# A change to a kernel

A Trainium2 kernel in raw Bass. Each change is traced through the code before it is run; then its result is given, and at the end why.

## The inputs

From the reference program:

~~~python
D_MODEL = 1024
BATCH = 1
SEQ = 256
DEPTH = 1
MIX_W = D_MODEL
HEAD_DIM = 64
ATTN_W = MIX_W // 2
N_ATTN_HEADS = ATTN_W // HEAD_DIM
N_KV_HEADS = 2
KV_W = N_KV_HEADS * HEAD_DIM
WINDOW = 128
BLOCK = 128
RET_W = MIX_W - ATTN_W
N_RET_HEADS = 4
RET_HEAD_DIM = RET_W // N_RET_HEADS
RET_CHUNK = 128
IN_W = ATTN_W + 2 * KV_W + 4 * RET_W
D_FF = 2816
CONV_WIDTH = 3
RMS_EPS = 1e-6
GN_EPS = 1e-6
MASK_VALUE = -1e30
CHUNK = 64
N_HEADS_A = 4
HEAD_DIM_A = 64
WIDTH_A = N_HEADS_A * 2 * HEAD_DIM_A
Q_BLOCK = 128
N_HEADS_B = 8
HEAD_DIM_B = 64
WIDTH_B = N_HEADS_B * HEAD_DIM_B
N_PREV_CHUNKS = 8
REL_CLIP = 128
IN_COLS = 3 * WIDTH_A + 3 * WIDTH_B + 2 * D_MODEL
N_EXPERTS = 32
TOP_K = 4
D_FF_2 = 1024
SWIGLU_ALPHA = 1.702
SWIGLU_LIMIT = 7.0
EXPERT_BLOCK = 128
DEEPNORM_ALPHA = (2 * DEPTH) ** 0.25
DEEPNORM_BETA = (8 * DEPTH) ** -0.25
LN_EPS = 1e-5
_drawn_inputs = setup_inputs
def setup_inputs(seed=0):
    out = dict(first_inputs(seed))
    for name, value in second_inputs(seed + 1).items():
        if name != "x":
            out[name + "_2"] = value
    return out
def setup_inputs(seed=0):
    import zlib
    import numpy as np
    out = dict(_drawn_inputs(seed))
    spreads = {}
    factors = {'mix_post_norm': 2.766,
     'ffn_pre_norm': 2.836,
     'conv_b': 5.997,
     'ffn_post_norm': 4.146,
     'b_gate_2': 8.0,
     'lambda_q1_2': 8.0,
     'lambda_k1_2': 8.0,
     'lambda_q2_2': 64.0,
     'lambda_k2_2': 52.688,
     'subln_w_2': 7.486,
     'rel_bias_2': 8.0,
     'w_branch_b_2': 2.949,
     'ln1_b_2': 2.677,
     'b_router_2': 19.418,
     'b_exp_in_2': 26.366,
     'b_exp_out_2': 8.0,
     'ln2_b_2': 2.85}
    for name, (base, spread) in spreads.items():
        noise = np.random.default_rng([zlib.crc32(name.encode()), seed]).standard_normal(out[name].shape)
        drawn = base * np.exp(spread * noise) if base else spread * noise
        out[name] = __import__('jax').numpy.asarray(drawn.astype(out[name].dtype))
    for name, factor in factors.items():
        out[name] = (out[name] * factor).astype(out[name].dtype)
    return out
~~~

## The kernel

This version passes the check below. Parts that the changes do not touch are left out, as marked.

~~~python
from contextlib import ExitStack
import numpy as np
import concourse.bass as bass
from concourse import mybir
F32 = mybir.dt.float32
BF16 = mybir.dt.bfloat16
I32 = mybir.dt.int32
U32 = mybir.dt.uint32
F32R = mybir.dt.float32r
ALU = mybir.AluOpType
ACT = mybir.ActivationFunctionType
AX = mybir.AxisListType
P = 128
D = 1024
SEQ = 256
T = SEQ // P
KD = D // P
HEAD = 64
RET_HEADS, RET_DIM = 4, 128
F_UP = 2816
NF = F_UP // P
E = 32
FE = 1024
XS = 32
# ... lines 25 to 32 left out
HALF = 512
KEYS = P + 2 * P
NEG = -1e30
RMS_EPS, GN_EPS, LN_EPS = 1e-6, 1e-6, 1e-5
ALPHA = 2.0 ** 0.25
LAM_INIT = 0.8 - 0.6
ALIBI_HEADS, BAND_HEADS = 4, 8
# ... lines 40 to 42 left out
IDENT, AEYE, FLIP, TRI, ONES, IOTA, OWN, EXPI, RANKS = 0, 128, 256, 384, 512, 640, 736, 769, 801
STAY = 833
MASK1, DECAY, ROTQ, ROTK = 0, KEYS, KEYS + 4 * KEYS, KEYS + 4 * KEYS + 512
TAB1 = KEYS + 4 * KEYS + 1024
TAP0, TAP1, PRE1, PRE2, BGATE, TAP2, CBIAS = 0, 44, 88, 96, 104, 120, 164
NCOL = 208
def tables():
    i, j = np.arange(P)[:, None], np.arange(P)[None, :]
    stay = np.zeros((P, STAY), np.float32)
# ... lines 52 to 69 left out
        at = DECAY + h * KEYS
# ... lines 71 to 78 left out
        for at, s in ((ROTQ, 1.0), (ROTK, RET_DIM ** -0.5)):
            t1[:, at + 256 * t:at + 256 * t + P] = s * np.cos(turn)
            t1[:, at + 256 * t + P:at + 256 * t + 256] = s * sign * np.sin(turn)
    alibi = np.zeros((P, ALIBI_HEADS, KEYS), np.float32)
# ... lines 83 to 87 left out
    return {"tab_stay": stay, "tab_mix1": t1, "tab_alibi": alibi}
EVENTS = """
x_in tab_stay_in tab1_in cols_in small_in router_in tab2_in rows_in rows_out toep_in toep_ps toep_ready ln12_in bias_in
# ... lines 91 to 101 stand in the diff
h1_ready final_ready out_done
own_ready picks_ready gather_ps xT_ready order_ready
gu_part gu_early g_ready u_ready gu_ready sig_ready a_ready aT_ps aT_ready source_ready back_ps back_ready y_part y_early y_ready combined
""".split()
def program(nc, ins, out):
    x_dram = ins["x"].rearrange("b (t p) d -> p (b t) d", p=P)
    out_dram = out.rearrange("b (t p) d -> p (b t) d", p=P)
    with ExitStack() as ctx:
# ... lines 110 to 113 left out
        FF_PLACE = 2048
        M2_PLACE = 20224
        W2 = 3
# ... lines 117 to 124 stand in the diff
        big_mem = ctx.enter_context(nc.sbuf_tensor("big_mem", [P, KD * 2 * FE + KD * D], F32))
        late = ctx.enter_context(nc.sbuf_tensor("late", [P, T * D], F32))
# ... lines 127 to 143 left out
        cols8 = [v.rearrange("p (k n) -> p k n", k=KD) for v in slot]
        rows4 = [v.rearrange("p (k n) -> p k n", k=4) for v in slot]
# ... lines 146 to 156 stand in the diff
            ("gateT", (16, SEQ)), ("oD", (T, HALF)), ("oaT", (4, SEQ)), ("obT", (4, SEQ)),
            ("junk", (T, P)), ("alibi", (ALIBI_HEADS, KEYS)), ("toep", (BAND_HEADS, SEQ))])
        assert sum(int(np.prod(v.shape[1:])) for v in m2.values()) <= M2_PLACE
        m2["tmp"] = m2["score"][:, 0, 0:2 * SEQ].rearrange("p (a n) -> p a n", a=2)
        at = sum(int(np.prod(m2[n].shape[1:])) for n in ("score", "turned", "qaT", "kaT", "va", "qbT", "kbT", "vb", "gateT"))
        toep_flipped = big_mem[:, at:at + BAND_HEADS * SEQ].rearrange("p (h k) -> p h k", h=BAND_HEADS)
# ... lines 163 to 167 left out
        hT_lo, = splits(("hT_lo", F32R, KD, SEQ))
        hT = sb("hT", KD, SEQ)
        mergedT = late[:].rearrange("p (k n) -> p k n", k=KD)
        h1 = late[:].rearrange("p (t d) -> p t d", t=T)
# ... lines 172 to 175 left out
        bc = sb("bc", 4, D)
        stay = sb("stay", STAY)
        stage = sb("stage", 2, P)
        cols = sb("cols", NCOL)
# ... lines 180 to 185 left out
        stat = sb("stat", 64)
        bn = sb("bn", 32)
# ... lines 188 to 194 left out
        gate = sb("gate", T, E + 1)
# ... lines 196 to 207 left out
        ident = stay[:, IDENT:IDENT + P]
# ... lines 209 to 211 left out
        ps = ctx.enter_context(nc.psum_tensor("ps", [P, 8, 512], F32))
        block = ctx.enter_context(nc.Block())
        def both(banks):
            return ps[:, banks:banks + 2, :].rearrange("p a b -> p (a b)")
        UP = 8
        def uses(n):
            return len([i for i in range(n % 3, n + 1, 3) if i != UP])
# ... lines 219 to 231 stand in the diff
            eng.wait_ge(s[f"slot{n % 3}_in"], 16 * uses(n))
        def w_cols(name, c0, n):
# ... lines 234 to 241 left out
        def _(sp):
            def load(n, src):
# ... lines 244 to 246 left out
                dst = kind[n % 3][:, :src.shape[1], :src.shape[2]]
# ... lines 248 to 277 left out
            with sp.Fori(1, NF // 2) as j:
                for u in range(2):
                    for g in range(2):
                        sp.wait_ge(s[f"lo{2 * u + g}"], j)
                        load_up(j, u, g)
            for c in range(6):
                if 9 + c == UP + 3:
                    sp.wait_ge(s["lo2"], NF // 2)
                load(9 + c, w_rows("w_down", 4 * c, min(4, NF - 4 * c)))
# ... lines 287 to 293 stand in the diff
            load(26, w_rows("w_branch_b_2", 0, 4))
            for n in range(2):
# ... lines 296 to 302 left out
            for part in range(3):
                sp.dma_start(moe["bias"][E * part:E * (part + 1), 0:2 * FE], ins["b_exp_in_2"][0]).then_inc(s["bias_in"], 16)
            sp.dma_start(moe["bias"][0:E, 2 * FE:], ins["b_exp_out_2"][0]).then_inc(s["bias_in"], 16)
            sp.wait_ge(s["counts_ready"], 1)
            done = sp.alloc_register("sp_done")
            sp.reg_mov(done, 0)
            sp.wait_ge(s["order_ready"], 1)
            with sp.Fori(1, E) as e:
                before = sp.value_load(order[0:1, bass.ds(e - 1, 1)], min_val=0, max_val=E - 1)
# ... lines 312 to 327 left out
        def _(pool):
            pool.wait_ge(s["rows_in"], 16)
            nc.gpsimd.tensor_copy(rows[0:BAND_HEADS, 0:PAD], rows[0:BAND_HEADS, PAD:PAD + 1].broadcast_to([BAND_HEADS, PAD])).then_inc(s["rows_ready"], 1)
# ... lines 331 to 337 stand in the diff
            nc.gpsimd.memset(moe["bias"], 0.0).then_inc(s["bias_zeroed"], 1)
            nc.gpsimd.memset(moe["gateT"], 0.0).then_inc(s["gateT_zeroed"], 1)
        @block.tensor
# ... lines 341 to 348 stand in the diff
                    for t in range(T):
                        last = nc.tensor.transpose(ps[:, k // 2, 256 * (k % 2) + P * t:256 * (k % 2) + P * (t + 1)],
                                                   src[:, t, P * k:P * (k + 1)], ident)
                    if k % 2:
# ... lines 353 to 358 stand in the diff
                for c in range(4):
# ... lines 360 to 364 left out
            def proj_tok(n, bank, waits):
# ... lines 366 to 466 left out
            for r in range(2):
                b = 4 + 2 * r
                pe.wait_ge(s["pv_out"], 3 + r)
                for m in range(2):
                    hd = 2 * r + m
# ... lines 472 to 474 left out
            for r in range(2):
                b = 4 + 2 * r
                pe.wait_ge(s["decay_ready"], r + 1)
                for m in range(2):
                    hd = 2 * r + m
                    v = [m1["vr"][:, t, P * hd:P * (hd + 1)] for t in range(T)]
                    w = m1["inner"][:, hd, :]
                    mm(ps[:, b, P * m:P * (m + 1)], w[:, 0:P], v[0], start=True, stop=True)
# ... lines 483 to 511 stand in the diff
                    for g in range(2):
# ... lines 513 to 547 stand in the diff
            def split_tok(n, bank, waits):
                pe.wait_ge(s["proj_act"], waits)
                for i in range(4):
                    p = 4 * (n - 15) + i
                    pe.wait_ge(s["m2_lo"], p + 1)
                    for z in range(2):
                        k = 2 * i + z
                        for t in range(T):
                            tok = slice(P * t, P * (t + 1))
                            mm(ps[:, bank + t, :], hT2_hi[:, k, tok], split_piece(w2_hi, p)[:, z, :], start=(k == 0), stop=False)
# ... lines 558 to 568 stand in the diff
            split_T(18, 2, 17)
# ... lines 570 to 606 left out
            for n in range(2):
                landed(pe, 27 + n)
                for t in range(T):
# ... lines 610 to 612 left out
                    if n == 1:
# ... lines 614 to 620 stand in the diff
                    last = mm(ps[:, 4, E * t:E * (t + 1)], hT[:, k, P * t:P * (t + 1)], router[:, k, :], start=(k == 0), stop=(k == KD - 1))
# ... lines 622 to 652 left out
            def gu(blocks, landed_all, tokens_all):
                def each(at, m, stationary, weights, start, stop):
                    w = D * m // P
                    bank = 4 + at // XS
# ... lines 657 to 676 left out
            def turn_a(at, m):
                w = D * m // P
                for c in range(w // P):
                    place = ps[:, 5, P * c:P * (c + 1)] if m > XS else ps[:, 4 + at // XS, SEQ + P * c:SEQ + P * (c + 1)]
# ... lines 681 to 783 left out
        def _(act):
            run = nc.scalar.activation
# ... lines 786 to 788 left out
            act.dma_start(stay[:], ins["tab_stay"]).then_inc(s["tab_stay_in"], 16)
            nc.scalar.preload_act_table(ACT.Sqrt)
            roots = [0]
            def root(place):
                roots[0] += 1
                act.wait_ge(s["square_ready"], roots[0])
                run(place, place, ACT.Sqrt).then_inc(s["root_ready"], 1)
            def norm_roots():
                for t in range(T):
                    root(bn[:, 16 * t + 13:16 * t + 14])
            def squares(src, n):
                for t in range(T):
# ... lines 801 to 814 stand in the diff
            def exps(u):
# ... lines 816 to 869 left out
            for t in range(T):
                act.wait_ge(s["proj_ps"], 10 + t)
                run(m1["gate"][:, t, :], ps[:, t, :], ACT.Silu).then_inc(s["proj_act"], 1)
            attend(4, 0, 4)
            copied(12, m1["qrT"].rearrange("p a b -> p (a b)"), both(2))
            attend(5, 0, 4)
# ... lines 876 to 904 stand in the diff
                for g in range(2):
                    f = 2 * j + u + NF * g
# ... lines 907 to 909 left out
            def gelu(j, u):
                act.wait_ge(s[f"conv{u}"], j + 2)
                run(ff["gelu"][:, u, :], ff["conv"][:, u, 0, :], ACT.Gelu_apprx_tanh).then_inc(s[f"gelu{u}"], 1)
            def y_high(j, u):
                act.wait_ge(s[f"y{u}"], j + 2)
                run(y_hi[:, bass.ds(2 * j + u, 1), :].rearrange("p a b -> p (a b)"), ff["y"][:, u, :], ACT.Copy).then_inc(s[f"y{u}_hi"], 1)
            def high_down(k):
                b = k % 4
                if b == 0:
                    landed(act, 9 + k // 4)
                act.wait_ge(s[f"step{b}"], NF // 2 + k // 4)
                run(w_hi[:, b, :], rows4[(9 + k // 4) % 3][:, b, :], ACT.Copy).then_inc(s[f"hi{b}"], 1)
# ... lines 922 to 932 left out
            nc.scalar.preload_act_table(ACT.Gelu_apprx_tanh)
# ... lines 934 to 965 stand in the diff
                high(p + 3)
                if n >= 17:
                    exps(n - 13)
                if n not in BY_ROWS:
                    act.wait_ge(s["m2_step"], p + 2)
                    copy(0, ps[:, bank, :]).then_inc(s["proj_act"], 1)
                high(p + 4)
                high(p + 5)
                act.wait_ge(s["m2_step"], p + 4)
                if n in BY_ROWS:
                    copy(0, ps[:, bank, :]).then_inc(s["proj_act"], 1)
                copy(1, ps[:, bank + 1, :]).then_inc(s["proj_act"], 1)
# ... lines 978 to 1008 left out
            for i in range(2):
                for g in range(2):
                    c = KD * g + 4 * i
                    v = m2["gateT"][:, c:c + 4, :].rearrange("p a b -> p (a b)")
# ... lines 1013 to 1019 stand in the diff
                run(gate[:, t, 0:E], lg[:, t, :], ACT.Exp, bias=ssum[:, t:t + 1]).then_inc(s["own_act"], 1)
            act.wait_ge(s["gateT_zeroed"], 1)
            act.wait_ge(s["gateT_ps"], 1)
            run(moe["gateT"][0:E, :], ps[0:E, 6, 0:SEQ], ACT.Copy).then_inc(s["gateT_ready"], 1)
            def part(name, at, m):
                return moe[name][:, KD * at:KD * at + D * m // P]
            def sigmoid(index, at, m):
                act.wait_ge(s["g_ready"], index + 1)
                run(part("sig", at, m), part("g", at, m), ACT.Sigmoid, scale=1.702).then_inc(s["sig_ready"], 1)
            def tokens_in(lo, hi, n):
                act.wait_ge(s["gather_ps"], n)
                run(moe["xT"][:, lo:hi, :].rearrange("p k m -> p (k m)"), ps[:, 7, 0:(hi - lo) * SLOTS], ACT.Copy).then_inc(s["xT_ready"], 1)
# ... lines 1032 to 1082 left out
        def _(dve):
            v = nc.vector
            chain = ctx.enter_context(nc.semaphore("dve_chain"))
            links, powers = [0], [0]
            def link(ins_):
# ... lines 1088 to 1094 stand in the diff
                    if scale is None:
# ... lines 1096 to 1110 stand in the diff
                dve.wait_ge(s["root_ready"], powers[0])
                link(v.reciprocal(dst, dst))
            def rms_h(n, sq):
                dve.wait_ge(s["sq_done"], sq)
                r = stat[:, 2 * n:2 * n + 2]
                power(r, r, 1.0 / D, RMS_EPS)
                for t in range(T):
                    last = v.tensor_scalar(h[:, t, :], x[:, t, :], stat[:, 2 * n + t:2 * n + t + 1], None, ALU.mult)
                last.then_inc(s["h_ready"], 1)
            def squared(place, scale, eps):
                powers[0] += 1
                v.tensor_scalar(place, place, scale, eps, ALU.mult, ALU.add).then_inc(s["square_ready"], 1)
                return powers[0]
# ... lines 1124 to 1141 stand in the diff
                    st = bn[:, 16 * t:16 * t + 12].rearrange("p (a c) -> p a c", a=2)
                    for a in range(2):
                        last = v.bn_stats(st[:, a, :], src(t)[:, HALF * a:HALF * (a + 1)])
                    link(last)
                    link(v.bn_aggr(mv[t], bn[:, 16 * t:16 * t + 12]))
                    taken[t] = squared(mv[t][:, 1:2], 1.0, LN_EPS)
                def scaled(t, place):
                    inverted(mv[t][:, 1:2], taken[t])
# ... lines 1150 to 1163 stand in the diff
                    if t and between is not None:
                        shifted(0, place).then_inc(ready, 1)
                    moments(t)
                    scaled(t, place)
                    if t or between is None:
                        shifted(t, place).then_inc(ready, 1)
            def softmax(u):
# ... lines 1171 to 1178 left out
                else:
                    hd = 2 * (u - 8)
                    v.scalar_tensor_tensor(sc[:, :, 0:P], raw[:, :, 0:P], HEAD ** -0.5, m2["toep"][:, hd:hd + 2, P:SEQ], ALU.mult, ALU.add)
                    link(v.scalar_tensor_tensor(sc[:, :, P:KEYS], raw[:, :, P:KEYS], HEAD ** -0.5, m2["toep"][:, hd:hd + 2, :], ALU.mult, ALU.add))
# ... lines 1183 to 1224 left out
            v.tensor_copy(m1["kva"], both(2)[:, 0:3 * SEQ]).then_inc(s["kva_ready"], 1)
            dve.wait_ge(s["tab1_in"], 16)
            dve.wait_ge(s["small_in"], 16 * 11)
            def rotate(raw, rot, at, need):
                dve.wait_ge(s["proj_act"], need)
                for t in range(T):
                    pair = lambda b: b[:, t, :].rearrange("p (h d z) -> p h d z", h=RET_HEADS, z=2)
# ... lines 1232 to 1237 left out
                        last = v.tensor_tensor(pair(m1["swap"])[:, :, :, z], pair(raw)[:, :, :, 1 - z],
                                               sin[:, :, z].unsqueeze(1).broadcast_to([P, RET_HEADS, RET_DIM // 2]), ALU.mult)
                    link(last)
                    last = v.tensor_tensor(rot[:, t, :], rot[:, t, :], m1["swap"][:, t, :], ALU.add)
# ... lines 1242 to 1252 left out
                v.tensor_tensor(m1["inner"][:, 2 * r:2 * r + 2, :], ps[:, b:b + 2, 0:KEYS], dec[:, 2 * r:2 * r + 2, :], ALU.mult).then_inc(s["decay_ready"], 1)
            dve.wait_ge(s["proj_act"], 10)
            mvs, taken = [stat[:, 16 + 8 * r:24 + 8 * r] for r in range(2)], []
# ... lines 1256 to 1265 left out
            for r in range(2):
                b, mv = 4 + 2 * r, mvs[r]
                inverted(mv[:, 1:8:2], taken[r])
                for i in range(4):
                    t, m = i // 2, i % 2
                    last = v.tensor_scalar(m1["ret"][:, t, P * (2 * r + m):P * (2 * r + m + 1)], ps[:, b, P * i:P * (i + 1)],
                                           mv[:, 2 * i:2 * i + 1], mv[:, 2 * i + 1:2 * i + 2], ALU.subtract, ALU.mult)
# ... lines 1273 to 1285 stand in the diff
                dve.sem_inc(s[f"y{u}_lo"], 1)
            fchain = ctx.enter_context(nc.semaphore("first_tap"))
            def low_down(k):
                b = k % 4
                dve.wait_ge(s[f"hi{b}"], NF // 2 + k // 4 + 1)
                v.tensor_tensor(w_lo[:, b, :], rows4[(9 + k // 4) % 3][:, b, :], w_hi[:, b, :].bitcast(F32), ALU.subtract).then_inc(s[f"lo{b}"], 1)
# ... lines 1292 to 1306 left out
            def y_low(j, u):
                place = lambda parts: parts[:, bass.ds(2 * j + u, 1), :].rearrange("p a b -> p (a b)")
                dve.wait_ge(s[f"y{u}_hi"], j + 1)
                v.tensor_tensor(place(y_lo), ff["y"][:, u, :], place(y_hi).bitcast(F32), ALU.subtract).then_inc(s[f"y{u}_lo"], 1)
            def dve_up(j, split_next):
# ... lines 1312 to 1317 left out
                taps(j, 1)
# ... lines 1319 to 1335 stand in the diff
            last.then_inc(s["own_dve"], 1)
            v.tensor_scalar(subw[:], subw[:], 1.0 - LAM_INIT, None, ALU.mult)
# ... lines 1338 to 1340 left out
            dve.wait_ge(s["tab2_in"], 16)
            dve.wait_ge(s["toep_ready"], 1)
# ... lines 1343 to 1347 left out
            for m in range(KD):
# ... lines 1349 to 1352 left out
                v.tensor_tensor(mergedT[:, m, :], mergedT[:, m, :], m2["tmp"][:, m % 2, :], ALU.add).then_inc(s["merged_ready"], 1)
            dve.wait_ge(s["ln12_in"], 64)
            def mixed_in(t):
# ... lines 1356 to 1362 stand in the diff
                    r = slice(E, 2 * E) if n == 0 else slice(2 * E, 3 * E)
# ... lines 1364 to 1366 left out
                    v.tensor_tensor(rest, rest, bias_parts[r, :], ALU.subtract).then_inc(s["bias_split"], 1)
# ... lines 1368 to 1425 left out
            def swiglu(index, at, m):
                w = D * m // P
                g, u, sig, a = (moe[z][:, KD * at:KD * at + w] for z in ("g", "u", "sig", "a"))
                bank = 4 + at // XS
# ... lines 1430 to 1528 left out
    arrays, ins = {}, {}
# ... lines 1530 to 1532 left out
        ins[name] = nc.dram_tensor("in_" + name, a.shape, F32, kind="ExternalInput").ap()
# ... lines 1534 to 1537 left out
~~~

## The check

Each version is built for the chip and then run in the instruction-level simulator with its race detector on. The run must end, and the outputs must be finite and agree with the reference within bounds. A version can fail by a data race, a semaphore race, a deadlock, NaN or inf, wrong values, a read of memory that it has not written, or a refusal by the build. The simulator fills memory that was never written with NaN and refuses most reads of bytes that still belong to an earlier tile.

## Change 1, to the kernel above

~~~diff
--- before.py
+++ after.py
@@ -91,11 +91,12 @@
 slot0_in slot1_in slot2_in up0_in up1_in
 own_act own_dve square_ready root_ready
 sq_done h_ready cols_ps cols_ready hT_ps hT_act hT_dve
+h_tile tile_ps tile_hi ffn_ps
 proj_ps proj_act kva_ready
 scores_ps biased exps_done probs_ready turn_ps turn_ev pv_ps pv_out
 rot_ready inner_ps decay_ready ret_ps ret_ready
 mixed_ps post_ready
-hi0 hi1 hi2 hi3 lo0 lo1 lo2 lo3 step0 step1 step2 step3 hT_hi hT_lo y0_hi y1_hi y0_lo y1_lo m2_hi m2_lo m2_step oD_ready
+hi0 hi1 hi2 hi3 lo0 lo1 lo2 lo3 step0 step1 step2 step3 hT_lo y0_hi y1_hi y0_lo y1_lo m2_hi m2_lo m2_step oD_ready
 aff0 aff1 conv0 conv1 gelu0 gelu1 y0 y1
 slot_used gates_ready branch_ps merged_ready out_ps
 rows_ready logits_ps sel_ready gates_done gateT_ps gateT_ready rank_ps counts_ready bias_zeroed bias_split gateT_zeroed
@@ -117,8 +118,8 @@
         def splits(*places):
             with ExitStack() as early:
                 return [early.enter_context(nc.sbuf_tensor(name, [P, *shape], dt)) for name, dt, *shape in places]
-        y_hi, y_lo, _, hT_hi, w_hi, w_lo = splits(
-            ("y_hi", F32R, NF, SEQ), ("y_lo", F32R, NF, SEQ), ("ff_place", F32, FF_PLACE),
+        y_hi, y_lo, early_piece, hT_hi, w_hi, w_lo = splits(
+            ("y_hi", F32R, NF, SEQ), ("y_lo", F32R, NF, SEQ), ("early_piece", F32R, 2, FF_PLACE // 2),
             ("hT_hi", F32R, KD, SEQ), ("w_hi", F32R, 4, D), ("w_lo", F32R, 4, D))
         _, w2_hi, w2_lo, hT2_hi = splits(
             ("m2_place", F32, M2_PLACE), ("w2_hi", F32R, W2, D), ("w2_lo", F32R, W2, D), ("hT2_hi", F32R, KD, SEQ))
@@ -146,11 +147,13 @@
         up_slot = [slot[2][:, 2048 * u:2048 * (u + 1)].rearrange("p (k g n) -> p k g n", k=KD, g=2) for u in range(2)]
         win = big_mem[:, 0:KD * 2 * FE].rearrange("p (k n) -> p k n", k=KD)
         wout = big_mem[:, KD * 2 * FE:].rearrange("p (k n) -> p k n", k=KD)
+        W_PLACE = 2 * NF * SEQ + FF_PLACE + KD * SEQ
+        GATE_END = 8 * KEYS + 4 * SEQ + 3 * SEQ + 8 * SEQ + T * HALF + KD * SEQ + T * HALF + RET_HEADS * KEYS + T * HALF
         attn = [("score", (2, 2 * KEYS)), ("turned", (2, 2 * KEYS))]
         m1 = carve(big_mem, attn + [
-            ("qT", (4, SEQ)), ("kva", (3 * SEQ,)), ("qraw", (T, HALF)), ("kraw", (T, HALF)), ("swap", (T, HALF)),
-            ("qrot", (T, HALF)), ("krot", (T, HALF)), ("qrT", (4, SEQ)), ("krT", (4, SEQ)), ("vr", (T, HALF)),
-            ("gate", (T, HALF)), ("inner", (RET_HEADS, KEYS)), ("ret", (T, HALF)), ("catT", (KD, SEQ)), ("tab", (TAB1,))])
+            ("qT", (4, SEQ)), ("kva", (3 * SEQ,)), ("qrT", (4, SEQ)), ("krT", (4, SEQ)), ("vr", (T, HALF)),
+            ("catT", (KD, SEQ)), ("ret", (T, HALF)), ("inner", (RET_HEADS, KEYS)), ("gate", (T, HALF)), ("spare", (W_PLACE - GATE_END,)),
+            ("qraw", (T, HALF)), ("kraw", (T, HALF)), ("swap", (T, HALF)), ("qrot", (T, HALF)), ("krot", (T, HALF)), ("tab", (TAB1,))])
         ff = carve(big_mem, [("splits", (2 * NF * SEQ,)), ("conv", (2, 2, SEQ)), ("gelu", (2, SEQ)), ("y", (2, SEQ))])
         m2 = carve(big_mem, attn + [
             ("qaT", (4, SEQ)), ("kaT", (4, SEQ)), ("va", (T, HALF)), ("qbT", (4, SEQ)), ("kbT", (4, SEQ)), ("vb", (T, HALF)),
@@ -219,13 +222,18 @@
         used = dict(enumerate([("proj_ps", c) for c in (2, 3, 5, 7, 9, 11)] + [("slot_used", 1), ("mixed_ps", 2), ("lo3", NF // 2)]
                               + [("lo3", NF // 2 + c) for c in range(1, 6)] + [("lo1", NF // 2 + 6)]
                               + [("m2_lo", 4 * c) for c in range(1, 11)] + [("branch_ps", KD)] * 2 + [("slot_used", 2)]))
+        first_piece = {w2_hi.name: early_piece[:, 0, :], w2_lo.name: early_piece[:, 1, :]}
+        PER_BANK = (4, 2)
+        def place1(t, k):
+            bank, at = (4 + k // 4, k % 4) if t == 0 else ((6, 7, 0, 1)[k // 2], k % 2)
+            return ps[:, bank, P * at:P * (at + 1)]
         def quarter(parts, b):
             return parts[:, b, :].rearrange("p (k n) -> p k n", k=KD)
         def piece(p):
             n, i = 15 + p // 4, p % 4
             return cols8[n % 3][:, 2 * i:2 * i + 2, :] if n in BY_ROWS else cols8[n % 3][:, :, P * i:P * (i + 1)]
         def split_piece(parts, p):
-            v = parts[:, p % W2, :]
+            v = parts[:, p % W2, :] if p else first_piece[parts.name]
             return v.rearrange("p (k n) -> p k n", k=2 if 15 + p // 4 in BY_ROWS else KD)
         BY_ROWS = (17, 20)
         def landed(eng, n):
@@ -287,7 +295,7 @@
             for c in range(10):
                 load(15 + c, w_cols("w_in_2", HALF * c, HALF))
                 if c == 2:
-                    sp.wait_ge(s["h_ready"], 3)
+                    sp.wait_ge(s["h_tile"], 2 * T)
                     for i, name in enumerate(("ln1_g_2", "ln1_b_2", "ln2_g_2", "ln2_b_2")):
                         sp.dma_start(bc[:, i, :], ins[name].partition_broadcast(P).rearrange("p a d -> p (a d)")).then_inc(s["ln12_in"], 16)
             load(25, w_rows("w_branch_a_2", 0, 4))
@@ -331,7 +339,8 @@
             with pool.Fori(0, NF // 2) as j:
                 pool.wait_ge(s["hi3"], j + 1)
                 nc.gpsimd.tensor_tensor(quarter(w_lo, 3), up_slot[1][:, :, 1, :], quarter(w_hi, 3).bitcast(F32), ALU.subtract).then_inc(s["lo3"], 1)
-            for p in range(40):
+            pool.wait_ge(s["m2_lo"], 2)
+            for p in range(2, 40):
                 pool.wait_ge(s["m2_hi"], p + 1)
                 nc.gpsimd.tensor_tensor(split_piece(w2_lo, p), piece(p), split_piece(w2_hi, p).bitcast(F32), ALU.subtract).then_inc(s["m2_lo"], 1)
             pool.wait_ge(s["out_ps"], T)
@@ -341,8 +350,8 @@
         def _(pe):
             mm = nc.tensor.matmul
             def to_hT(n, src):
-                if n < 3:
-                    pe.wait_ge(s["h_ready"], n + 1)
+                if n == 0:
+                    pe.wait_ge(s["h_ready"], 1)
                 else:
                     pe.wait_ge(s["h1_ready"], T)
                 for k in range(KD):
@@ -353,6 +362,13 @@
                         last.then_inc(s["hT_ps"], 1)
                 pe.wait_ge(s["hT_act"], 4 * (n + 1))
                 pe.wait_ge(s["hT_dve"], 4 * (n + 1))
+            def turn_tile(n, t):
+                pe.wait_ge(s["h_tile"], T * n + t + 1)
+                for k in range(KD):
+                    place = place1(t, k) if n == 0 else ps[:, 4 + 2 * t + k // 4, P * (k % 4):P * (k % 4 + 1)]
+                    last = nc.tensor.transpose(place, h[:, t, P * k:P * (k + 1)], ident)
+                    if k % 4 == 3 or (n == 0 and k % PER_BANK[t] == PER_BANK[t] - 1):
+                        last.then_inc(s["tile_ps"], 1)
             def proj_T(n, bank, w_of, waits):
                 landed(pe, n)
                 pe.wait_ge(s["proj_act"], waits)
@@ -483,29 +499,36 @@
                     mm(ps[:, b, SEQ + P * m:SEQ + P * (m + 1)], w[:, P:SEQ], v[0], start=True, stop=False)
                     last = mm(ps[:, b, SEQ + P * m:SEQ + P * (m + 1)], w[:, SEQ:KEYS], v[1], start=False, stop=True)
                 last.then_inc(s["ret_ps"], 1)
+            def mixed(n, t, lo, hi):
+                for k in range(lo, hi):
+                    last = mm(ps[:, 2 * t + n, :], m1["catT"][:, k, P * t:P * (t + 1)], cols8[(6 + n) % 3][:, k, :],
+                              start=(k == 0), stop=(k == KD - 1))
+                return last
+            pe.wait_ge(s["pv_out"], 4)
+            landed(pe, 6)
+            for t in range(T):
+                mixed(0, t, 0, 4)
             pe.wait_ge(s["ret_ready"], 2)
             for hd in range(RET_HEADS):
                 for t in range(T):
-                    last = nc.tensor.transpose(ps[:, hd // 2, 256 * (hd % 2) + P * t:256 * (hd % 2) + P * (t + 1)],
+                    last = nc.tensor.transpose(ps[:, 5 + 2 * (hd // 2), 256 * (hd % 2) + P * t:256 * (hd % 2) + P * (t + 1)],
                                                m1["ret"][:, t, P * hd:P * (hd + 1)], ident)
             last.then_inc(s["proj_ps"], 1)
+            landed(pe, 7)
+            for t in range(T):
+                mixed(1, t, 0, 4)
             pe.wait_ge(s["proj_act"], 13)
-            for n in range(2):
-                landed(pe, 6 + n)
-                for t in range(T):
-                    for k in range(KD):
-                        last = mm(ps[:, 2 - 2 * t + n, :], m1["catT"][:, k, P * t:P * (t + 1)], cols8[(6 + n) % 3][:, k, :],
-                                  start=(k == 0), stop=(k == KD - 1))
-                    if n == 1:
-                        last.then_inc(s["mixed_ps"], 1)
-                if n == 0:
+            for t in range(T):
+                last = mixed(0, t, 4, KD)
+                if t == T - 1:
                     last.then_inc(s["slot_used"], 1)
-            to_hT(1, h)
+                mixed(1, t, 4, KD).then_inc(s["mixed_ps"], 1)
+            for t in range(T):
+                turn_tile(0, t)
             def three(out, hi, lo, x_hi, x_lo, start, stop):
                 mm(out, hi, x_hi, start=start, stop=False)
                 mm(out, hi, x_lo, start=False, stop=False)
                 return mm(out, lo, x_hi, start=False, stop=stop)
-            pe.wait_ge(s["hT_lo"], 4)
             with pe.Fori(0, NF // 2) as j:
                 for u in range(2):
                     pe.wait_ge(s[f"conv{u}"], j + 1)
@@ -513,35 +536,52 @@
                         b = 2 * u + g
                         pe.wait_ge(s[f"lo{b}"], j + 1)
                         for k in range(KD):
+                            if u == 0 and g == 0 and k % 4 == 0:
+                                pe.wait_ge(s["hT_lo"], 3 * KD // 2 + k)
                             last = three(ps[:, 4 + u, SEQ * g:SEQ * (g + 1)], quarter(w_hi, b)[:, k, :], quarter(w_lo, b)[:, k, :],
                                          hT_hi[:, k, :], hT_lo[:, k, :], k == 0, k == KD - 1)
                         last.then_inc(s[f"step{b}"], 1)
-            for k in range(NF):
-                if k in (0, NF - 2):
-                    for u in range(2):
-                        pe.wait_ge(s[f"y{u}_lo"], NF // 2 + (k > 0))
+            def down(k, t):
                 b = k % 4
-                pe.wait_ge(s[f"lo{b}"], NF // 2 + k // 4 + 1)
-                for t in range(T):
-                    tok = slice(P * t, P * (t + 1))
-                    for n in range(2):
-                        col = slice(HALF * n, HALF * (n + 1))
-                        out_t = ps[:, 2 * t + n, :]
-                        mm(out_t, y_hi[:, k, tok], w_hi[:, b, col], start=(k == 0), stop=False)
-                        mm(out_t, y_hi[:, k, tok], w_lo[:, b, col], start=False, stop=False)
-                        last = mm(out_t, y_lo[:, k, tok], w_hi[:, b, col], start=False, stop=(k == NF - 1))
-                last.then_inc(s[f"step{b}"], 1)
+                tok = slice(P * t, P * (t + 1))
+                for n in range(2):
+                    col = slice(HALF * n, HALF * (n + 1))
+                    out_t = ps[:, 2 * t + n, :]
+                    mm(out_t, y_hi[:, k, tok], w_hi[:, b, col], start=(k == 0), stop=False)
+                    mm(out_t, y_hi[:, k, tok], w_lo[:, b, col], start=False, stop=False)
+                    last = mm(out_t, y_lo[:, k, tok], w_hi[:, b, col], start=False, stop=(k == NF - 1))
+                return last
+            for u in range(2):
+                pe.wait_ge(s[f"y{u}_lo"], NF // 2)
+            for k in range(NF - 4):
+                pe.wait_ge(s[f"lo{k % 4}"], NF // 2 + k // 4 + 1)
+                down(k, 0)
+                down(k, 1).then_inc(s[f"step{k % 4}"], 1)
+            for u in range(2):
+                pe.wait_ge(s[f"y{u}_lo"], NF // 2 + 1)
+            for k in range(NF - 4, NF):
+                pe.wait_ge(s[f"lo{k % 4}"], NF // 2 + k // 4 + 1)
+                last = down(k, 0)
+            last.then_inc(s["ffn_ps"], 1)
+            for k in range(NF - 4, NF):
+                last = down(k, 1)
+            last.then_inc(s["ffn_ps"], 1)
+            turn_tile(1, 0)
             pe.wait_ge(s["toep_in"], 16)
+            pe.wait_ge(s["post_ready"], 2 * T)
             for i in range(4):
-                last = mm(ps[:, 4 + i, :], stay[:, FLIP:FLIP + P], toep_flipped[:, 2 * i:2 * i + 2, :], start=True, stop=True)
-            last.then_inc(s["toep_ps"], 1)
-            to_hT(2, h)
+                last = mm(ps[:, i, :], stay[:, FLIP:FLIP + P], toep_flipped[:, 2 * i:2 * i + 2, :], start=True, stop=True)
+                if i % 2:
+                    last.then_inc(s["toep_ps"], 1)
+            turn_tile(1, 1)
             def split_T(n, bank, waits):
                 pe.wait_ge(s["proj_act"], waits)
                 for c in range(4):
                     p = 4 * (n - 15) + c
                     pe.wait_ge(s["m2_lo"], p + 1)
                     for k in range(KD):
+                        if p == 0 and k % 4 == 0:
+                            pe.wait_ge(s["hT_lo"], T * KD + 3 + k // 4)
                         last = three(ps[:, bank + c // 2, 256 * (c % 2):256 * (c % 2) + SEQ], split_piece(w2_hi, p)[:, k, :], split_piece(w2_lo, p)[:, k, :],
                                      hT2_hi[:, k, :], hT_lo[:, k, :], k == 0, k == KD - 1)
                     last.then_inc(s["m2_step"], 1)
@@ -558,11 +598,11 @@
                             mm(ps[:, bank + t, :], hT2_hi[:, k, tok], split_piece(w2_lo, p)[:, z, :], start=False, stop=False)
                             last = mm(ps[:, bank + t, :], hT_lo[:, k, tok], split_piece(w2_hi, p)[:, z, :], start=False, stop=(k == KD - 1))
                     last.then_inc(s["m2_step"], 1)
-            pe.wait_ge(s["hT_lo"], 8)
+            pe.wait_ge(s["toep_ready"], 1)
             split_T(15, 0, 13)
+            pe.wait_ge(s["toep_ready"], 2)
             split_T(16, 2, 13)
             pe.wait_ge(s["proj_act"], 17)
-            pe.wait_ge(s["toep_ready"], 1)
             attend(4, 4, 12)
             split_tok(17, 0, 15)
             attend(5, 4, 12)
@@ -614,7 +654,7 @@
                         last.then_inc(s["out_ps"], 1)
                 if n == 0:
                     last.then_inc(s["slot_used"], 1)
-            to_hT(3, h1)
+            to_hT(1, h1)
             pe.wait_ge(s["router_in"], 16)
             for t in range(T):
                 for k in range(KD):
@@ -801,14 +841,24 @@
                     last = run(h[:, t, :], src(t), ACT.Square, accum_out=stat[:, 2 * n + t:2 * n + t + 1])
                     last.then_inc(s["sq_done"], 1)
                 root(stat[:, 2 * n:2 * n + 2])
-            def act_hT(n, scale, high=None):
+            def act_hT(n, scale):
                 for k in (0, 1, 4, 5):
                     act.wait_ge(s["hT_ps"], 4 * n + k // 2 + 1)
                     sc = 1.0 if scale is None else cols[:, scale + k:scale + k + 1]
                     run(hT[:, k, :], ps[:, k // 2, SEQ * (k % 2):SEQ * (k % 2 + 1)], ACT.Copy, scale=sc).then_inc(s["hT_act"], 1)
-                    if high is not None and k % 2:
-                        act.wait_ge(s["hT_act"], 4 * n + (2 if k == 1 else 4))
-                        run(high[:, k - 1:k + 1, :], hT[:, k - 1:k + 1, :], ACT.Copy).then_inc(s["hT_hi"], 1)
+            def tile_high(t):
+                each = PER_BANK[t]
+                for k in range(KD):
+                    if k % each == 0:
+                        act.wait_ge(s["tile_ps"], 2 * t + k // each + 1)
+                    last = run(hT_hi[:, k, P * t:P * (t + 1)], place1(t, k), ACT.Copy, scale=cols[:, PRE2 + k:PRE2 + k + 1])
+                    if k % each == each - 1:
+                        last.then_inc(s["tile_hi"], 1)
+            def tile_high2(t):
+                for q in range(2):
+                    act.wait_ge(s["tile_ps"], 6 + 2 * t + q + 1)
+                    run(hT2_hi[:, 4 * q:4 * q + 4, P * t:P * (t + 1)], ps[:, 4 + 2 * t + q, :].rearrange("p (k n) -> p k n", k=4),
+                        ACT.Copy).then_inc(s["tile_hi"], 1)
             def copied(n, dst, src):
                 act.wait_ge(s["proj_ps"], n)
                 run(dst, src, ACT.Copy).then_inc(s["proj_act"], 1)
@@ -876,29 +926,26 @@
             copied(13, m1["krT"].rearrange("p a b -> p (a b)"), both(2))
             for r in range(2):
                 root(stat[:, 17 + 8 * r:24 + 8 * r:2])
-            copied(14, m1["catT"][:, 4:8, :].rearrange("p a b -> p (a b)"), both(0))
+            copied(14, m1["catT"][:, 4:8, :].rearrange("p (r a) b -> p r (a b)", r=2), ps[:, 5:8:2, :])
             nc.scalar.preload_act_table(ACT.Sqrt)
-            for t in range(T):
-                act.wait_ge(s["mixed_ps"], t + 1)
-                run(h[:, t, :], both(2 - 2 * t), ACT.Square, accum_out=stat[:, 2 + t:3 + t]).then_inc(s["sq_done"], 1)
-                root(stat[:, 2 + t:3 + t])
-                if t == 0:
-                    act.wait_ge(s["post_ready"], 1)
-                    run(h[:, 0, :], x[:, 0, :], ACT.Square, accum_out=stat[:, 4:5]).then_inc(s["sq_done"], 1)
             def high_up(j, b):
                 u, g = b // 2, b % 2
                 act.wait_ge(s[f"up{u}_in"], 32 * j + 32)
                 if not isinstance(j, int):
                     act.wait_ge(s[f"step{b}"], j)
                 run(quarter(w_hi, b), up_slot[u][:, :, g, :], ACT.Copy).then_inc(s[f"hi{b}"], 1)
-            high_up(0, 0)
-            high_up(0, 1)
-            act.wait_ge(s["post_ready"], 2)
-            run(h[:, 1, :], x[:, 1, :], ACT.Square, accum_out=stat[:, 5:6]).then_inc(s["sq_done"], 1)
-            root(stat[:, 4:6])
-            act_hT(1, PRE2, hT_hi)
-            high_up(0, 2)
-            high_up(0, 3)
+            for q in range(4):
+                high_up(0, q)
+            for t in range(T):
+                act.wait_ge(s["mixed_ps"], t + 1)
+                run(h[:, t, :], both(2 * t), ACT.Square, accum_out=stat[:, 2 + t:3 + t]).then_inc(s["sq_done"], 1)
+                root(stat[:, 2 + t:3 + t])
+                if t == 1:
+                    tile_high(0)
+                act.wait_ge(s["post_ready"], t + 1)
+                run(h[:, t, :], x[:, t, :], ACT.Square, accum_out=stat[:, 4 + t:5 + t]).then_inc(s["sq_done"], 1)
+                root(stat[:, 4 + t:5 + t])
+            tile_high(1)
             def affine(j, u):
                 act.wait_ge(s[f"step{2 * u + 1}"], j + 1)
                 act.wait_ge(s[f"y{u}"], j + 1)
@@ -934,32 +981,39 @@
             with act.Fori(1, NF // 2) as j:
                 act_up(j - 1, lambda b: high_up(j, b))
             act_up(NF // 2 - 1, high_down)
-            for k in range(4, NF):
-                high_down(k)
-            nc.scalar.preload_act_table(ACT.Sqrt)
-            act.wait_ge(s["step1"], NF // 2 + 6)
-            act.dma_start(m2["alibi"], ins["tab_alibi"]).then_inc(s["tab2_in"], 16)
+            act.wait_ge(s["step3"], NF // 2)
             act.wait_ge(s["rows_out"], 16)
             toep = bass.AP(rows_dram[:, :].tensor, 1, [[1, P], [ROW, BAND_HEADS], [1, SEQ]])
             act.dma_start(toep_flipped, toep).then_inc(s["toep_in"], 16)
-            for t in range(T):
-                run(h[:, t, :], both(2 * t), ACT.Square, accum_out=stat[:, 6 + t:7 + t]).then_inc(s["sq_done"], 1)
-            for t in range(T):
-                root(stat[:, 6 + t:7 + t])
-            act.wait_ge(s["toep_ps"], 1)
-            run(m2["toep"].rearrange("p h k -> p (h k)"), ps[:, 4:8, :].rearrange("p a b -> p (a b)"), ACT.Copy).then_inc(s["toep_ready"], 1)
-            norm_roots()
+            for k in range(4, NF):
+                high_down(k)
             def high(p):
                 if p >= 40:
                     return
                 if p % 4 == 0:
                     landed(act, 15 + p // 4)
-                if p >= W2:
+                if p > W2:
                     act.wait_ge(s["m2_step"], p - W2 + 1)
                 run(split_piece(w2_hi, p), piece(p), ACT.Copy).then_inc(s["m2_hi"], 1)
-            for p in range(W2):
-                high(p)
-            act_hT(2, None, hT2_hi)
+            def toep_half(i):
+                act.wait_ge(s["toep_ps"], i + 1)
+                run(m2["toep"][:, 4 * i:4 * i + 4, :].rearrange("p h k -> p (h k)"), both(2 * i), ACT.Copy).then_inc(s["toep_ready"], 1)
+            high(0)
+            nc.scalar.preload_act_table(ACT.Sqrt)
+            for t in range(T):
+                act.wait_ge(s["ffn_ps"], t + 1)
+                run(h[:, t, :], both(2 * t), ACT.Square, accum_out=stat[:, 6 + t:7 + t]).then_inc(s["sq_done"], 1)
+                root(stat[:, 6 + t:7 + t])
+                if t == 1:
+                    act.dma_start(m2["alibi"], ins["tab_alibi"]).then_inc(s["tab2_in"], 16)
+                    act.wait_ge(s["post_ready"], 2 * T)
+                    tile_high2(0)
+                root(bn[:, 16 * t + 13:16 * t + 14])
+            toep_half(0)
+            tile_high2(1)
+            high(1)
+            toep_half(1)
+            high(2)
             def chunk(n, copy):
                 p = 4 * (n - 15)
                 bank = 0 if (n - 15) % 2 == 0 else 2
@@ -1013,7 +1067,7 @@
                     run(v, v, ACT.Sigmoid).then_inc(s["gates_ready"], 1)
             nc.scalar.preload_act_table(ACT.Sqrt)
             norm_roots()
-            act_hT(3, None)
+            act_hT(1, None)
             nc.scalar.preload_act_table(ACT.Exp)
             act.wait_ge(s["own_dve"], 2)
             for t in range(T):
@@ -1088,7 +1142,7 @@
                 links[0] += 1
                 ins_.then_inc(chain, 1)
                 dve.wait_ge(chain, links[0])
-            def dve_hT(n, scale, high=None):
+            def dve_hT(n, scale):
                 for k in (2, 3, 6, 7):
                     dve.wait_ge(s["hT_ps"], 4 * n + k // 2 + 1)
                     src = ps[:, k // 2, SEQ * (k % 2):SEQ * (k % 2 + 1)]
@@ -1096,15 +1150,18 @@
                         v.tensor_copy(hT[:, k, :], src).then_inc(s["hT_dve"], 1)
                     else:
                         v.tensor_scalar(hT[:, k, :], src, cols[:, scale + k:scale + k + 1], None, ALU.mult).then_inc(s["hT_dve"], 1)
-                    if high is not None and k % 2:
-                        dve.wait_ge(s["hT_dve"], 4 * n + (2 if k == 3 else 4))
-                        link(v.tensor_copy(high[:, k - 1:k + 1, :], hT[:, k - 1:k + 1, :]))
-                if high is not None:
-                    for q, done in ((0, 1), (1, 0), (2, 2), (3, 0)):
-                        if done:
-                            dve.wait_ge(s["hT_hi"], 2 * (n - 1) + done)
-                        pair = slice(2 * q, 2 * q + 2)
-                        v.tensor_tensor(hT_lo[:, pair, :], hT[:, pair, :], high[:, pair, :].bitcast(F32), ALU.subtract).then_inc(s["hT_lo"], 1)
+            def tile_low(t):
+                for k in range(KD):
+                    dve.wait_ge(s["tile_hi"], 2 * t + k // PER_BANK[t] + 1)
+                    tok = slice(P * t, P * (t + 1))
+                    v.scalar_tensor_tensor(hT_lo[:, k, tok], place1(t, k), cols[:, PRE2 + k:PRE2 + k + 1],
+                                           hT_hi[:, k, tok].bitcast(F32), ALU.mult, ALU.subtract).then_inc(s["hT_lo"], 1)
+            def tile_low2(t):
+                for q in range(2):
+                    dve.wait_ge(s["tile_hi"], 6 + 2 * t + q + 1)
+                    four = (slice(4 * q, 4 * q + 4), slice(P * t, P * (t + 1)))
+                    v.tensor_tensor(hT_lo[:, four[0], four[1]], ps[:, 4 + 2 * t + q, :].rearrange("p (k n) -> p k n", k=4),
+                                    hT2_hi[:, four[0], four[1]].bitcast(F32), ALU.subtract).then_inc(s["hT_lo"], 1)
             def power(dst, src, scale, eps):
                 powers[0] += 1
                 v.tensor_scalar(dst, src, scale, eps, ALU.mult, ALU.add).then_inc(s["square_ready"], 1)
@@ -1124,18 +1181,11 @@
             def inverted(place, n):
                 dve.wait_ge(s["root_ready"], n)
                 link(v.reciprocal(place, place))
-            def add_normed(n, sq, banks, vec):
-                r = [stat[:, 2 * n + t:2 * n + t + 1] for t in range(T)]
-                taken = {}
-                for t in range(T):
-                    if t not in taken:
-                        for i in range(t, T if sq[1] == sq[0] + 1 else t + 1):
-                            dve.wait_ge(s["sq_done"], sq[i])
-                            taken[i] = squared(r[i], 1.0 / D, RMS_EPS)
-                    inverted(r[t], taken[t])
-                    link(v.scalar_tensor_tensor(h[:, t, :], both(banks(t)), r[t], bc[:, vec, :], ALU.mult, ALU.mult))
-                    v.tensor_tensor(x[:, t, :], x[:, t, :], h[:, t, :], ALU.add).then_inc(s["post_ready"], 1)
-            def layer_norm(dst, src, g, b, ready, before=None, between=None):
+            def normed(n, t, vec):
+                r = stat[:, n + t:n + t + 1]
+                inverted(r, squared(r, 1.0 / D, RMS_EPS))
+                link(v.scalar_tensor_tensor(h[:, t, :], both(2 * t), r, bc[:, vec, :], ALU.mult, ALU.mult))
+            def layer_norm(dst, src, g, b, ready, before, between=None):
                 mv = [bn[:, 16 * t + 12:16 * t + 14] for t in range(T)]
                 taken = {}
                 def moments(t):
@@ -1150,14 +1200,6 @@
                     link(v.scalar_tensor_tensor(place[:, t, :], src(t), mv[t][:, 0:1], bc[:, g, :], ALU.subtract, ALU.mult))
                 def shifted(t, place):
                     return v.scalar_tensor_tensor(dst[:, t, :], place[:, t, :], mv[t][:, 1:2], bc[:, b, :], ALU.mult, ALU.add)
-                if before is None:
-                    for t in range(T):
-                        moments(t)
-                    for t in range(T):
-                        scaled(t, dst)
-                        last = shifted(t, dst)
-                    last.then_inc(ready, 1)
-                    return
                 place = dst if between is None else between
                 for t in range(T):
                     before(t)
@@ -1273,13 +1315,22 @@
                 link(last)
                 w = slice(SEQ * r, SEQ * (r + 1))
                 v.tensor_tensor(m1["ret"][:, :, w], m1["ret"][:, :, w], m1["gate"][:, :, w], ALU.mult).then_inc(s["ret_ready"], 1)
-            add_normed(1, (3, 5), lambda t: 2 - 2 * t, 0)
-            rms_h(2, 6)
             def low_up(j, b):
                 dve.wait_ge(s[f"hi{b}"], j + 1)
                 v.tensor_tensor(quarter(w_lo, b), up_slot[b // 2][:, :, b % 2, :], quarter(w_hi, b).bitcast(F32), ALU.subtract).then_inc(s[f"lo{b}"], 1)
-            low_up(0, 0)
-            dve_hT(1, PRE2, hT_hi)
+            for q in range(3):
+                low_up(0, q)
+            for t in range(T):
+                dve.wait_ge(s["sq_done"], 3 + 2 * t)
+                normed(2, t, 0)
+                v.tensor_tensor(x[:, t, :], x[:, t, :], h[:, t, :], ALU.add).then_inc(s["post_ready"], 1)
+                if t == 1:
+                    tile_low(0)
+                dve.wait_ge(s["sq_done"], 4 + 2 * t)
+                r = stat[:, 4 + t:5 + t]
+                power(r, r, 1.0 / D, RMS_EPS)
+                v.tensor_scalar(h[:, t, :], x[:, t, :], r, None, ALU.mult).then_inc(s["h_tile"], 1)
+            tile_low(1)
             for u in range(2):
                 dve.sem_inc(s[f"conv{u}"], 1)
                 dve.sem_inc(s[f"y{u}"], 1)
@@ -1319,17 +1370,33 @@
                 split_next(3)
                 gated(j, 1)
                 y_low(j, 1)
-            low_up(0, 1)
-            low_up(0, 2)
             with dve.Fori(1, NF // 2) as j:
                 dve_up(j - 1, lambda b: low_up(j, b) if b < 3 else None)
             dve_up(NF // 2 - 1, low_down)
             for k in range(4, NF):
                 low_down(k)
-            add_normed(3, (7, 8), lambda t: 2 * t, 1)
-            dve.wait_ge(s["post_ready"], 4)
-            layer_norm(h, lambda t: x[:, t, :], 2, 3, s["h_ready"])
-            dve_hT(2, None, hT2_hi)
+            def low(p):
+                dve.wait_ge(s["m2_hi"], p + 1)
+                v.tensor_tensor(split_piece(w2_lo, p), piece(p), split_piece(w2_hi, p).bitcast(F32), ALU.subtract).then_inc(s["m2_lo"], 1)
+            low(0)
+            for t in range(T):
+                dve.wait_ge(s["sq_done"], 7 + t)
+                normed(6, t, 1)
+                v.tensor_tensor(h[:, t, :], x[:, t, :], h[:, t, :], ALU.add).then_inc(s["post_ready"], 1)
+                dve.wait_ge(s["post_ready"], T + t + 1)
+                mv, st = bn[:, 16 * t + 12:16 * t + 14], bn[:, 16 * t:16 * t + 12].rearrange("p (a c) -> p a c", a=2)
+                for a in range(2):
+                    last = v.bn_stats(st[:, a, :], h[:, t, HALF * a:HALF * (a + 1)])
+                link(last)
+                link(v.bn_aggr(mv, bn[:, 16 * t:16 * t + 12]))
+                taken_t = squared(mv[:, 1:2], 1.0, LN_EPS)
+                if t == 1:
+                    tile_low2(0)
+                inverted(mv[:, 1:2], taken_t)
+                link(v.scalar_tensor_tensor(h[:, t, :], h[:, t, :], mv[:, 0:1], bc[:, 2, :], ALU.subtract, ALU.mult))
+                v.scalar_tensor_tensor(h[:, t, :], h[:, t, :], mv[:, 1:2], bc[:, 3, :], ALU.mult, ALU.add).then_inc(s["h_tile"], 1)
+            tile_low2(1)
+            low(1)
             for i in range(2):
                 link(v.tensor_tensor(lamv[:, 2 * i, :], lamv[:, 2 * i, :], lamv[:, 2 * i + 1, :], ALU.mult))
                 last = v.tensor_reduce(lam[:, i:i + 1], lamv[:, 2 * i, :], AX.X, ALU.add)
@@ -1356,7 +1423,7 @@
                 dve.wait_ge(s["out_ps"], t + 1)
                 link(v.scalar_tensor_tensor(x[:, t, :], h[:, t, :], ALPHA, both(2 * t), ALU.mult, ALU.add))
             layer_norm(h1, lambda t: x[:, t, :], 0, 1, s["h1_ready"], mixed_in, x)
-            dve_hT(3, None)
+            dve_hT(1, None)
             def bias_rest(*steps):
                 dve.wait_ge(s["bias_in"], 16 * 4)
                 for n in steps:
~~~

### Trace

1. Hunks in order.
- Semaphores: adds `h_tile tile_ps tile_hi ffn_ps`, drops `hT_hi`.
- `ff_place` becomes F32R `early_piece`.
- `m1` is reordered and gains `spare`.
- Adds `first_piece` and `place1`.
- SP waits `h_tile` 4.
- Pool starts at p=2.
- PE: `turn_tile`, `mixed` on banks 0-3, ret transposes on banks 5 and 7, `down`, toeplitz on banks 0-3.
- ACT: `tile_high`, `tile_high2`, reordered roots, `toep_half`.
- DVE: `tile_low`, `tile_low2`, `normed`, `low(0)`, `low(1)`.
- Last transpose: `to_hT(1, h1)`.

2. Does the `m1` layout fit and match? In fp32 words: score and turned 3072, qT to 4096, kva to 4864, qrT and krT to 6912, vr to 7936, catT to 9984, ret to 11008, inner to 12544, gate to 13568. That equals GATE_END. W_PLACE = 11264+2048+2048 = 15360, so spare is 1792. The five raw and rotated buffers end at 20480 and tab at 23424, below 24576. Space closes.

3. Early `high_up(0, q)` writes w_hi [15360,19456), over qraw, kraw, swap and qrot. Is a reader left? ACT has passed `copied(14, ...)`, whose `proj_ps` 14 follows PE's `ret_ready` 2. Rotation and decay on DVE precede `ret_ready`, and qrot was turned before inner. w_lo [19456,23552) covers krot and tab. DVE and Pool write it after `hi{b}`, which carries the same order. catT at 7936 lies outside both, so mixed may still read it.

4. Split `mixed`. Banks 2t+n each hold one group: k 0..3, then 4..7, with start only at k=0. The ret transposes sit in banks 5 and 7, so no bits of banks 0-3 are cleared. Are banks 5 and 7 free? Their last reader was the DVE decay product, and PE waited `decay_ready` 2. Banks 2,3 were read by `copied(13)` for krT, which inner needs; the exact PE wait is in left-out lines. `pv_out` 4 covers catT[0:4]. `copied(14)` reads `ps[:, 5:8:2, :]`, head hd at bank 5+2*(hd//2), matching catT[4+hd]. Slot 0 is released by the last `mixed(0, 1, 4, KD)`, slot 1 by `mixed_ps` 2.

5. First norm counts. ACT roots: stat 2, 4, 3, 5. DVE powers: `normed(2,0)` stat 2, then 4, then 3, then 5. `sq_done` is 3, 4, 5, 6 on both sides. At t=1 ACT enters `tile_high(0)`, needing `h_tile` 1, which DVE gave in trip 0. DVE's `tile_low(0)` follows `post_ready` 2 and waits only on `tile_hi`. No cycle.

6. `tile_ps`, n=0: t=0 increments at k=3,7 (1,2); t=1 at k=1,3,5,7 (3..6). Waits 2t+k//PER_BANK+1 give 1,2 and 3..6; `tile_hi` is identical. Tile 1 goes to banks 6,7,0,1. Could bank 0 still be read? PE waits `h_tile` 2, after ACT's square and DVE's `normed(2, 0)` on both(0). ACT and DVE never share a bank, since each bank is handed over whole.

7. Operands: `scalar_tensor_tensor` has one PSUM tensor, legal because the Trainium skill's PSUM page allows VectorE one PSUM tensor input. Its output is in SBUF. hT_hi [13312,15360) covers gate's tail, dead after `ret_ready` 2.

8. Up loop: `hT_lo` waits are 12 at k=0 and 16 at k=4. At 12, tile 0 is whole and tile 1 has k 0..3, exactly the operands of k 0..3; banks 4,5 are read out. `lo0..lo2` get their first increment from `low_up(0, q)`, and the later pair is removed, so totals stay 11 at loop end.

9. Down: steps are incremented for k 0..17. `high_down(21)` needs step1 16: 11 plus k=1,5,9,13,17 is 16. k=20 needs step0 16 and has it; k=18,19 need 15 and have it. `y{u}_lo` 11 covers blocks through 19, and 12 is awaited before k=18. `lo1` reaches 17 for SP's load. No hang.

10. The toeplitz DMA goes to word 13312, length 2048, exactly hT_hi. `act.wait_ge(s["step3"], NF // 2)` marks the last up matmul done, so the overwrite is ordered.

11. `early_piece` [11264,13312) is conv (half 0) and gelu plus y (half 1). `high(0)` overwrites conv after ACT's last `y_high`, which waited for DVE's gated product. `low(0)` overwrites gelu and y after DVE's own `y_low` and, through `m2_hi`, after ACT's `y_high`. gateT reuses the area only for later chunks. Closed.

12. Piece slots: p=3 takes w2 slot 0, which piece 0 no longer occupies, so `if p > W2` is sound. p=4 waits `m2_step` 2, which is piece 1. `m2_lo`: DVE gives 1 and 2, Pool waits 2 before adding 3, so increments are ordered.

13. Second norm. Roots on ACT: stat 6, bn 13, stat 7, bn 29; DVE asks in that order. At t=1 ACT waits `post_ready` 4 before `tile_high2(0)`; DVE posts it before `tile_low2(0)`, and PE needs only `h_tile` 3. Does hT2_hi [26368,28416) hit live data? It passes late's end at 26624 into a left-out allocation, possibly x. The sum now goes to h, and the last x read precedes `post_ready` 4. `tile_ps` 7..10 matches 6+2t+q+1.

14. Toeplitz on banks 0-3 waits `post_ready` 4, after every read of the FFN sums. `split_T(15, 0)` waits `toep_ready` 1 for banks 0,1, and `split_T(16, 2)` waits 2. hT_lo waits 19 and 20 match 16 plus four, and 20 also frees banks 4-7 for attend.

15. DVE still has `dve.wait_ge(s["toep_ready"], 1)`, yet heads 4..7 come with increment 2. Can softmax read them early? Scores for those units come from PE after it waited `toep_ready` 2, so a DVE that takes those scores is ordered behind both halves. The score wait itself is in left-out softmax lines, but its raw operand must come from those scores.

16. The bc reload waits `h_tile` 4, after both shifts. The final `to_hT(1, h1)` waits 8 on `hT_act` and `hT_dve`, given by calls 0 and 1. `layer_norm` now requires `before`; the shown call passes `mixed_in`, and the last call is left out.

17. No fault found. The riskiest new access is hT2_hi and the toeplitz halves over recently live places, closed by `post_ready` 2*T and PE's `toep_ready` 2. The forecast is a pass, with residual doubt in unseen waits.

Verdict before the run: it passes the check (chance of passing: 83 in 100).

### Result

The version passed the check. It also gave the right result on a Trainium2 chip.

## Why change 1 passed

A near version failed with a data race:

~~~text
PsumBankConflict: PSUM bank conflict (core 0): DVE READ(ps) and the earlier Activation READ(ps) both use PSUM bank 4, partitions 0-31, and nothing orders them: the earlier instruction is Activation instruction #69 and engine DVE is only synchronized with Activation instructions through #66.
Prior Instruction I-3336 : ACT Activation out=[dt.float32r@hT_hi_set+768:[[2048, 128], [1, 128]]] in=[dt.float32@ps_set+2432:[[4096, 128], [1, 128]], 0, dt.float32@cols_set+99:[[208, 128], [1, 1]], 0] func=ActivationFunctionType.Copy  update:S[tile_hi]++1
[cut]
~~~

From that version to this one:

~~~diff
--- before.py
+++ after.py
@@ -224,4 +224,8 @@
                               + [("m2_lo", 4 * c) for c in range(1, 11)] + [("branch_ps", KD)] * 2 + [("slot_used", 2)]))
         first_piece = {w2_hi.name: early_piece[:, 0, :], w2_lo.name: early_piece[:, 1, :]}
+        PER_BANK = (4, 2)
+        def place1(t, k):
+            bank, at = (4 + k // 4, k % 4) if t == 0 else ((6, 7, 0, 1)[k // 2], k % 2)
+            return ps[:, bank, P * at:P * (at + 1)]
         def quarter(parts, b):
             return parts[:, b, :].rearrange("p (k n) -> p k n", k=KD)
@@ -362,6 +366,7 @@
                 pe.wait_ge(s["h_tile"], T * n + t + 1)
                 for k in range(KD):
-                    last = nc.tensor.transpose(ps[:, 4 + 2 * t + k // 4, P * (k % 4):P * (k % 4 + 1)], h[:, t, P * k:P * (k + 1)], ident)
-                    if k % 4 == 3:
+                    place = place1(t, k) if n == 0 else ps[:, 4 + 2 * t + k // 4, P * (k % 4):P * (k % 4 + 1)]
+                    last = nc.tensor.transpose(place, h[:, t, P * k:P * (k + 1)], ident)
+                    if k % 4 == 3 or (n == 0 and k % PER_BANK[t] == PER_BANK[t] - 1):
                         last.then_inc(s["tile_ps"], 1)
             def proj_T(n, bank, w_of, waits):
@@ -843,12 +848,14 @@
                     run(hT[:, k, :], ps[:, k // 2, SEQ * (k % 2):SEQ * (k % 2 + 1)], ACT.Copy, scale=sc).then_inc(s["hT_act"], 1)
             def tile_high(t):
+                each = PER_BANK[t]
                 for k in range(KD):
-                    if k % 4 == 0:
-                        act.wait_ge(s["tile_ps"], 2 * t + k // 4 + 1)
-                    run(hT_hi[:, k, P * t:P * (t + 1)], ps[:, 4 + 2 * t + k // 4, P * (k % 4):P * (k % 4 + 1)], ACT.Copy,
-                        scale=cols[:, PRE2 + k:PRE2 + k + 1]).then_inc(s["tile_hi"], 1)
+                    if k % each == 0:
+                        act.wait_ge(s["tile_ps"], 2 * t + k // each + 1)
+                    last = run(hT_hi[:, k, P * t:P * (t + 1)], place1(t, k), ACT.Copy, scale=cols[:, PRE2 + k:PRE2 + k + 1])
+                    if k % each == each - 1:
+                        last.then_inc(s["tile_hi"], 1)
             def tile_high2(t):
                 for q in range(2):
-                    act.wait_ge(s["tile_ps"], 2 * T + 2 * t + q + 1)
+                    act.wait_ge(s["tile_ps"], 6 + 2 * t + q + 1)
                     run(hT2_hi[:, 4 * q:4 * q + 4, P * t:P * (t + 1)], ps[:, 4 + 2 * t + q, :].rearrange("p (k n) -> p k n", k=4),
                         ACT.Copy).then_inc(s["tile_hi"], 1)
@@ -1146,11 +1153,11 @@
             def tile_low(t):
                 for k in range(KD):
-                    dve.wait_ge(s["tile_hi"], KD * t + k + 1)
+                    dve.wait_ge(s["tile_hi"], 2 * t + k // PER_BANK[t] + 1)
                     tok = slice(P * t, P * (t + 1))
-                    v.scalar_tensor_tensor(hT_lo[:, k, tok], ps[:, 4 + 2 * t + k // 4, P * (k % 4):P * (k % 4 + 1)], cols[:, PRE2 + k:PRE2 + k + 1],
+                    v.scalar_tensor_tensor(hT_lo[:, k, tok], place1(t, k), cols[:, PRE2 + k:PRE2 + k + 1],
                                            hT_hi[:, k, tok].bitcast(F32), ALU.mult, ALU.subtract).then_inc(s["hT_lo"], 1)
             def tile_low2(t):
                 for q in range(2):
-                    dve.wait_ge(s["tile_hi"], T * KD + 2 * t + q + 1)
+                    dve.wait_ge(s["tile_hi"], 6 + 2 * t + q + 1)
                     four = (slice(4 * q, 4 * q + 4), slice(P * t, P * (t + 1)))
                     v.tensor_tensor(hT_lo[:, four[0], four[1]], ps[:, 4 + 2 * t + q, :].rearrange("p (k n) -> p k n", k=4),
~~~

The first normalised tile is read from PSUM by two engines: ACT makes `hT_hi`, and DVE reads the same place for `hT_lo`. The PSUM page and the message both set the rule: two engines, two reads included, must be ordered per bank (per quadrant of it), not per address.

The near version put four blocks in each bank but incremented `tile_hi` after every block, and DVE waited `KD * t + k + 1`. The message's ACT read at `ps_set+2432` is 4*512+384, so bank 4, block k=3 of tile 0; `hT_hi_set+768` and `cols_set+99` agree. DVE was ordered only through ACT #66, which by count is block 0, so the pair is likely DVE's block 0 against ACT's block 3.

Here `if k % each == each - 1` posts once per bank, and DVE waits `2 * t + k // PER_BANK[t] + 1`. Tile 0 uses banks 4 and 5 with posts 1 and 2. Tile 1 uses banks 6, 7, 0 and 1 with posts 3 to 6. ACT has therefore left a bank before DVE enters it. `place1` puts two blocks in each of tile 1's banks. Banks 0 and 1 are free by then, because PE waits `h_tile` 2, after both readers of `both(0)`. The second norm waits from 6, matching the six posts.

The trace in hindsight. The forecast was right. Step 6 decided it: posts 1, 2 and 3 to 6, and "each bank is handed over whole", which is exactly what the near version lacked. Recounted and correct: GATE_END 13568, `hT_lo` waits 12, 16, 19 and 20, `step1` 16, `lo1` 17, and the toeplitz place at word 13312. Step 4 rested on a left-out PE wait for banks 2 and 3, step 15 on left-out score waits, and step 16 did not see the last `layer_norm` call. Step 13's "possibly x" was a guess about a left-out allocation. The pass shows no fault there in the simulator, and the chip run gave the right result, but neither shows which unseen line protects those places.

To carry over. When two engines read the same PSUM data in a pipeline, check that the semaphore post the second engine waits for comes after the first engine's last access to the whole bank, and recount later waits on that semaphore when the number of posts changes.
